# A change to a kernel

A Trainium2 kernel in Tile for eight cores. Each change is traced through the code before it is run; then its result is given, and at the end why.

## The inputs

From the reference program:

~~~python
D_MODEL = 1024
BATCH = 1
SEQ = 1024
DEPTH = 2
D_MIX = D_MODEL
GLA_HEADS = 4
GLA_WIDTH = D_MIX // 2
GLA_DV = GLA_WIDTH // GLA_HEADS
GLA_DK = GLA_DV // 2
GLA_LOWRANK = 16
GLA_TAU = 16.0
GLA_CHUNK = 64
DIL_HEADS = 4
DIL_WIDTH = D_MIX - GLA_WIDTH
DIL_HD = DIL_WIDTH // DIL_HEADS
DIL_PATTERNS = ((128, 1), (512, 4), (2048, 16))
ROPE_THETA = 10000.0
EPS = 1e-6
IN_SIZES = (GLA_HEADS * GLA_DK, GLA_HEADS * GLA_DK, GLA_WIDTH, GLA_WIDTH, GLA_LOWRANK,
            DIL_WIDTH, DIL_WIDTH, DIL_WIDTH, DIL_WIDTH)
IN_COLS = sum(IN_SIZES)
kernel_name = "hybrid_gla_dilated_parallel_heads"
_drawn_inputs = setup_float32
def setup_float32(seed: int = 0) -> dict:
    key = jax.random.key(0)
    ks = jax.random.split(key, 14)
    f = jnp.float32
    nrm = lambda k, shape, s: jax.random.normal(k, shape, f) * s
    return {
        "x": nrm(ks[0], (BATCH, SEQ, D_MODEL), 1.0),
        "c": nrm(ks[1], (BATCH, D_MODEL), 1.0),
        "w_ada": nrm(ks[2], (DEPTH, D_MODEL, 3 * D_MODEL), D_MODEL ** -0.5),
        "b_ada": nrm(ks[3], (DEPTH, 3 * D_MODEL), 0.02),
        "g_pre": 1.0 + nrm(ks[4], (DEPTH, D_MODEL), 0.02),
        "w_in": nrm(ks[5], (DEPTH, D_MODEL, IN_COLS), D_MODEL ** -0.5),
        "w_gate_up": nrm(ks[6], (DEPTH, GLA_LOWRANK, GLA_HEADS * GLA_DK), GLA_LOWRANK ** -0.5),
        "b_gate_up": nrm(ks[7], (DEPTH, GLA_HEADS * GLA_DK), 0.1),
        "g_gla": 1.0 + nrm(ks[8], (DEPTH, GLA_WIDTH), 0.02),
        "g_dil": 1.0 + nrm(ks[9], (DEPTH, DIL_WIDTH), 0.02),
        "w_out": nrm(ks[10], (DEPTH, D_MIX, D_MODEL), D_MIX ** -0.5),
        "g_post": 1.0 + nrm(ks[11], (DEPTH, D_MODEL), 0.02),
    }
def setup_float32(seed=0):
    import zlib
    import numpy as np
    out = dict(_drawn_inputs(seed))
    spreads = {}
    factors = {'g_gla': 4.886, 'g_dil': 5.12, 'g_post': 3.809}
    for name, (base, spread) in spreads.items():
        noise = np.random.default_rng([zlib.crc32(name.encode()), seed]).standard_normal(out[name].shape)
        drawn = base * np.exp(spread * noise) if base else spread * noise
        out[name] = __import__('jax').numpy.asarray(drawn.astype(out[name].dtype))
    for name, factor in factors.items():
        out[name] = (out[name] * factor).astype(out[name].dtype)
    return out
def setup_inputs():
    return {k: jnp.asarray(v).astype(jnp.bfloat16) for k, v in setup_float32(0).items()}
~~~

## The kernel

This version passes the check below. Lines that stand in the diff are not repeated here, as marked.

~~~python
import contextlib
import numpy as np
import ml_dtypes
import concourse.bass as bass
from concourse import mybir
BF = mybir.dt.bfloat16
F32 = mybir.dt.float32
ACT = mybir.ActivationFunctionType
ALU = mybir.AluOpType
AX = mybir.AxisListType
GROUPS = [list(range(8))]
EPS = 1e-6
NEG = -1e30
def input_shard_spec():
    r8 = ("core_a", "core_b", "hbm")
    return {
        "x": (None, r8, None),
        "w_ada": (None, None, r8),
        "b_ada": (None, r8),
    }
def make_tables():
    n = np.arange(128)
    u, tm = n // 64, n % 64
    same = u[:, None] == u[None, :]
    le = tm[:, None] <= tm[None, :]
    tb = (same & le) / 16.0
    te = (same & ~le) / 16.0
    ind = np.stack([(u == 0), (u == 1)], 1) / 16.0
    amask = (same & le).astype(np.float32)
    ident = np.eye(128)
    rot = np.zeros((128, 128))
    for m in range(64):
        rot[m + 64, m] = -1.0
        rot[m, m + 64] = 1.0
    ones = np.ones((128, 128))
    mean = np.full((128, 128), 1.0 / 128.0)
    q = np.arange(128)[:, None]
    k = np.arange(128)[None, :]
    own_add, own_c = [], []
    for dl in (3, 2, 1, 0):
        d = 128 * dl + q - k
        c = ((d >= 0) & (d <= 64)).astype(int) + ((d >= 0) & (d <= 256) & (d % 2 == 0)) + ((d >= 0) & (d % 8 == 0))
        own_add.append(np.where(c > 0, 0.0, NEG))
        own_c.append(c.T.astype(np.float32))
    own_c += [np.ones((128, 128)), np.ones((128, 128))]
    oth = []
    for s in range(2):
        row = []
        for dl in (1, 0):
            dist = 2 * (128 * dl + q - k) + 2 * s - 1
            row.append(np.where((dist >= 0) & (dist <= 128), 0.0, NEG))
        oth.append(np.concatenate(row, 1))
    cst = np.concatenate([tb, -tb, te, ind, amask, ident, rot, ones, mean] + own_add + own_c, 1)
    f = 10000.0 ** (-np.arange(0, 128, 2, dtype=np.float64) / 128.0)
    cs = np.zeros((2, 128, 1024))
    for par in range(2):
        ang = np.concatenate([f, f])[:, None] * (2 * np.arange(512) + par)[None, :]
        cs[par, :, :512] = np.cos(ang)
        cs[par, :, 512:] = np.sin(ang)
    b = ml_dtypes.bfloat16
    return cst.astype(b), np.stack(oth, 0).astype(b), cs.astype(b)
O_TB, O_NB, O_TE, O_IND = 0, 128, 256, 384
O_AM = 386
O_ID = O_AM + 128
O_ROT = O_ID + 128
O_ONE = O_ROT + 128
O_MEAN = O_ONE + 128
O_ADD = O_MEAN + 128
O_C = O_ADD + 512
O_END = O_C + 768
def kernel(tc, ins, outs):
    nc = tc.nc
    x_d, out_d = ins["x"], outs[0]
    cst_np, oth_np, cs_np = make_tables()
    idn_d = nc.inline_tensor(np.eye(128).astype(ml_dtypes.bfloat16), name="idn_tab")
    cst_d = nc.inline_tensor(cst_np, name="cst_tab")
    oth_d = nc.inline_tensor(oth_np, name="oth_tab")
    cs_d = nc.inline_tensor(cs_np, name="cs_tab")
    flag_d = nc.inline_tensor(np.stack([np.zeros((128, 1)), np.ones((128, 1))]).astype(np.float32), name="flag_tab")
    pid = nc.partition_id()
    s_ = pid % 2
    h_ = pid // 2
    half_ = pid // 4
    with contextlib.ExitStack() as es:
        es.enter_context(nc.allow_low_precision("bf16 compute"))
        es.enter_context(nc.allow_non_contiguous_dma("small vectors"))
        P1 = es.enter_context(tc.sbuf_pool(name="p1", bufs=1))
        P2 = es.enter_context(tc.sbuf_pool(name="p2", bufs=1))
        P3 = es.enter_context(tc.sbuf_pool(name="p3", bufs=2))
        PB = es.enter_context(tc.psum_pool(name="pb", bufs=2))
        PS = es.enter_context(tc.psum_pool(name="ps", bufs=4))
        def ps(dt=F32):
            return PS.tile([128, 512 if dt == F32 else 1024], dt, name="bank")
        def ps2():
            return PB.tile([128, 1024], F32, name="wide")
        nc.scalar.preload_act_table_set("natural_log_exp_and_others")
        modT = [P1.tile([128, 8, 3], F32, name=f"modT{l}") for l in range(2)]
        hP = [[P1.tile([128, 2, 8, 128], BF, name=f"hP{l}_{i}") for i in range(4)] for l in range(2)]
        stR = [P1.tile([64, 8, 128], BF, name=f"stR{l}") for l in range(2)]
        rg = [P1.tile([128, 8, 128], BF, name=f"rg{l}") for l in range(2)]
        rd = [P1.tile([128, 8, 64], BF, name=f"rd{l}") for l in range(2)]
# ... lines 102 to 108 stand in the diff
        csr = P1.tile([128, 2, 1024], BF, name="csr")
        oth = P1.tile([128, 256], BF, name="oth")
        flag = P1.tile([128, 1], F32, name="flag")
        W = [P1.tile([128, 8, 960], BF, name=f"W{l}") for l in range(2)]
        wlr = [P1.tile([128, 8, 16], BF, name=f"wlr{l}") for l in range(2)]
        wup = [P1.tile([16, 64], BF, name=f"wup{l}") for l in range(2)]
        bgz = [P1.tile([128, 64], BF, name=f"bgz{l}") for l in range(2)]
        wo = [P1.tile([128, 8, 1024], BF, name=f"wo{l}", tag="wo") for l in range(2)]
# ... lines 117 to 122 stand in the diff
        nc.vector.memset(dd[:, 0:1], 1.0)
        for l in range(2):
            nc.vector.memset(bgz[l][:], 0.0)
        SEG = {"q": (0, 0, 64), "k": (64, 256, 64), "v": (192, 512, 128), "z": (320, 1024, 128),
               "K": (576, 2064, 128), "Q": (448, 1552, 128), "V": (704, 2576, 128), "Z": (832, 3088, 128)}
        def load_seg(eng, l, names):
            wv = ins["w_in"][l].rearrange("(k p) c -> p k c", p=128)
            for nm in names:
                dst, off, n = SEG[nm]
                eng.dma_start(out=W[l][:, :, dst:dst + n], in_=wv[:, :, bass.ds(h_ * n + off, n)])
        def load_lr(eng, l):
            wv = ins["w_in"][l].rearrange("(k p) c -> p k c", p=128)
            eng.dma_start(out=wlr[l][:], in_=wv[:, :, 1536:1552])
# ... lines 136 to 171 stand in the diff
            sem = sems.pop(0)
            inc = cc.remote_dma_broadcast_einops(dst, src, remote_sem=sem, **kw)
            cc.wait_inc(sem, inc, acquire=[dst])
        def rstd_of(ss, n, name):
            t = P2.tile([128, 1], F32, name=name + "_a")
            nc.scalar.activation(t[:], ss, ACT.Ln, scale=1.0 / n, bias=epst[:])
            o = P2.tile([128, 1], F32, name=name + "_b")
# ... lines 179 to 187 stand in the diff
        r = P1.tile([128, 8], F32, name="c_r")
# ... lines 189 to 194 stand in the diff
            for m in range(3):
                for k in range(8):
# ... lines 197 to 203 stand in the diff
            nc.vector.scalar_tensor_tensor(gs[:], mt[:, 8:16], 1.0, VT[:, 8 + 8 * l:16 + 8 * l], ALU.add, ALU.mult)
            mods[l] = (mt, gs)
# ... lines 206 to 212 stand in the diff
            for hf in range(2):
                pg = ps()
                for d in range(4):
                    nc.tensor.matmul(pg[:, d * 128:(d + 1) * 128], ggx[:, hf * 4 + d, :], ident, start=True, stop=True)
                nc.scalar.copy(ggb[:, hf * 512:(hf + 1) * 512], pg[:])
            return ggb
        def fold_gate(l):
            plr = ps(BF)
            for k in range(8):
                nc.tensor.transpose(plr[0:16, k * 128:(k + 1) * 128], wlr[l][:, k, :], ident)
            lrT = P2.tile([16, 1024], BF, name="lrT")
            nc.vector.tensor_copy(lrT[:], plr[0:16, 0:1024])
            pwz = ps()
            for k in range(8):
                nc.tensor.matmul(pwz[:, k * 64:(k + 1) * 64], lrT[:, k * 128:(k + 1) * 128], wup[l][:], start=True, stop=True)
            nc.vector.tensor_copy(W[l][:, :, 128:192], pwz[:].rearrange("p (k c) -> p k c", k=8))
        def send_h(l, xbf, rs):
            mt, gs = mods[l]
            dg = P2.tile([128, 128], BF, name="dg")
# ... lines 232 to 246 stand in the diff
            nc.scalar.activation(e[:], e[:], ACT.Ln, bias=1.0)
            r = P2.tile([128, 512], BF, name="sg_r")
            nc.scalar.activation(r[:], e[:], ACT.Exp, scale=-1.0)
            zg = P2.tile([128, 512], BF, name=name, tag=name)
            nc.vector.scalar_tensor_tensor(zg[:], pz[:], g, r[:], ALU.mult, ALU.mult)
            return zg
        def layer(l, xt, last, hook):
            w = W[l]
            def hk(k):
                return hP[l][k // 2][:, k % 2]
            def own(k):
                return hk(k).rearrange("p r (j q) -> p (r j) q", q=2)[:, :, bass.ds(s_, 1)].rearrange("p a q -> p (a q)")
# ... lines 259 to 274 stand in the diff
            nc.scalar.activation(la_a[:], pgv[:, :, 128:192], ACT.Abs)
            la_e = P2.tile([128, 4, 64], F32, name="la_e")
            nc.scalar.activation(la_e[:], la_a[:], ACT.Exp, scale=-1.0)
            la_l = P2.tile([128, 4, 64], F32, name="la_l")
# ... lines 279 to 313 stand in the diff
                nc.tensor.matmul(pcs[0:64, u * 512 + t * 128:u * 512 + (t + 1) * 128], kend[64 * u:64 * u + 64, t, :],
                                 gv[64 * u:64 * u + 64, t, :], start=True, stop=True)
            Sf = P2.tile([64, 8, 128], F32, name="Sf")
            Sb = P2.tile([64, 8, 128], BF, name="Sb")
            def cs_of(n):
                return pcs[0:64, (n % 2) * 512 + (n // 2) * 128:(n % 2) * 512 + (n // 2 + 1) * 128]
            nc.vector.tensor_copy(Sf[:, 0, :], cs_of(0))
# ... lines 321 to 328 stand in the diff
            qeT = P2.tile([64, 512], BF, name="qeT")
# ... lines 330 to 341 stand in the diff
                o = P2.tile([128, 512], BF, name=f"roped{i}")
                if i == 0:
                    nc.scalar.mul(o[:], pr[:], 128.0 ** -0.5)
                else:
# ... lines 346 to 377 stand in the diff
                q_b = qT[:, b * 128:(b + 1) * 128]
                nc.tensor.matmul(sc_[:, 512 - no:512], q_b, kO[:, 0:no], start=True, stop=False)
                nc.tensor.matmul(sc_[:, 512 - no:512], ident, cst[:, O_ADD + 512 - no:O_ADD + 512], start=False, stop=True)
                nc.tensor.matmul(sc_[:, 512:512 + nx], q_b, kX[:, no - nx:no], start=True, stop=False)
                nc.tensor.matmul(sc_[:, 512:512 + nx], ident, oth[:, 256 - nx:256], start=False, stop=True)
                nm = P3.tile([128, 1], F32, name="nm")
                nc.vector.tensor_reduce(nm[:], sc_[:, 512 - no:512 + nx], AX.X, ALU.max, negate=True)
                pr = P3.tile([128, 768], BF, name="prob")
                nc.scalar.activation(pr[:, 0:no + nx], sc_[:, 512 - no:512 + nx], ACT.Exp, bias=nm[:])
                return pr
            def weigh(b, pr):
                nch = b + 1 + (2 if b else 1)
                pt = ps(BF)
                for j in range(nch):
                    nc.tensor.transpose(pt[:, j * 128:(j + 1) * 128], pr[:, j * 128:(j + 1) * 128], ident)
                pT = P3.tile([128, 768], BF, name="pT")
                c0 = O_C + 128 * (3 - b)
                nc.vector.tensor_tensor(pT[:, 0:nch * 128], pt[:, 0:nch * 128], cst[:, c0:c0 + nch * 128], ALU.mult)
                return pT
            def pv(b, pT, pO, pD, c):
                nch = b + 1 + (2 if b else 1)
                for j in range(nch):
                    vt = vr[:, 0, j, :] if j <= b else vr[:, 1, b - (nch - 1 - j), :]
                    nc.tensor.matmul(pO[:, c:c + 128], vt, pT[:, j * 128:(j + 1) * 128], start=(j == 0), stop=(j == nch - 1))
                for j in range(nch):
                    nc.tensor.matmul(pD[:, c:c + 128], onesm, pT[:, j * 128:(j + 1) * 128], start=(j == 0), stop=(j == nch - 1))
            yd = P1.tile([128, 8, 64], BF, name=f"yd{l}", tag="yd")
            ydf = yd[:].rearrange("p a b -> p (a b)")
            def finish(b0, pOD):
                c = slice(b0 * 128, b0 * 128 + 256)
                sqd = P3.tile([128, 256], BF, name="sqd")
                nc.scalar.activation(sqd[:], pOD[:, 0:256], ACT.Square)
                ed = P3.tile([128, 256], F32, name="ed")
                nc.scalar.activation(ed[:], pOD[:, 256:512], ACT.Square, scale=EPS ** 0.5)
                pmd = ps()
                nc.tensor.matmul(pmd[:, 0:256], meanm, sqd[:], start=True, stop=True)
                ozd = P3.tile([128, 256], BF, name="ozd")
                nc.vector.tensor_tensor(ozd[:], pOD[:, 0:256], zgD[:, c], ALU.mult)
                nc.vector.tensor_tensor(ed[:], pmd[:, 0:256], ed[:], ALU.add)
                nc.scalar.activation(ed[:], ed[:], ACT.Ln)
                rzd = P3.tile([128, 256], BF, name="rzd")
                nc.scalar.activation(rzd[:], ed[:], ACT.Exp, scale=-0.5)
# ... lines 420 to 429 stand in the diff
            for n in range(1, 8):
                nc.tensor.matmul(po[:, n * 64:(n + 1) * 64], Sb[:, n - 1, :], qeT[:, n * 64:(n + 1) * 64], start=False, stop=False)
            nc.tensor.matmul(po[:], stR[l][:, bass.ds(h_ * 2, 1), :].rearrange("p a f -> p (a f)"),
                             qdT[:].rearrange("p n i -> p (n i)"), start=False, stop=True)
            sq = P2.tile([128, 512], BF, name="sq")
            nc.scalar.activation(sq[:], po[:], ACT.Square)
            oz = P2.tile([128, 512], BF, name="oz")
            nc.vector.tensor_tensor(oz[:], po[:], zgG[:], ALU.mult)
            pm = ps()
            nc.tensor.matmul(pm[:], meanm, sq[:], start=True, stop=True)
            pOD1 = ps()
            pv(3, pT3, pOD1[:, 0:256], pOD1[:, 256:512], 128)
            pT2 = weigh(2, pr2)
            pr0 = scores(0)
            rl = P2.tile([128, 512], F32, name="rl")
            nc.scalar.activation(rl[:], pm[:], ACT.Ln, bias=epst[:])
            rr = P2.tile([128, 512], BF, name="rr")
            nc.scalar.activation(rr[:], rl[:], ACT.Exp, scale=-0.5)
            yg = P1.tile([128, 2, 512], BF, name=f"yg{l}", tag="yg")
            nc.vector.tensor_tensor(yg[:, 0, :], oz[:], rr[:], ALU.mult)
            nc.vector.tensor_tensor(yg[:, 1, :], oz[:], rr[:], ALU.mult)
            bcast(rg[l][:], yg[:].rearrange("p a (t f) -> p (a t) f", t=4), rearrange="R p S f -> S p R f")
            pv(2, pT2, pOD1[:, 0:256], pOD1[:, 256:512], 0)
            pT1 = weigh(1, pr1)
            finish(2, pOD1)
            pOD0 = ps()
            pv(1, pT1, pOD0[:, 0:256], pOD0[:, 256:512], 128)
            pT0 = weigh(0, pr0)
            pv(0, pT0, pOD0[:, 0:256], pOD0[:, 256:512], 0)
            finish(0, pOD0)
            bcast(rd[l][:], yd[:], rearrange="R p S f -> S p R f")
# ... lines 461 to 488 stand in the diff
                cs = slice(hf * 512, (hf + 1) * 512)
                nc.vector.scalar_tensor_tensor(xn[:, cs], uu[:, cs], rs[:], xt[:, cs], ALU.mult, ALU.add)
# ... lines 491 to 522 stand in the diff
            eng.dma_start(out=ov[:, :, hf * 512:(hf + 1) * 512], in_=fin[hf][:])
~~~

## The check

Each version is built for the chip and then run in the instruction-level simulator with its race detector on. The run must end, and the outputs must be finite and agree with the reference within bounds. A version can fail by a data race, a semaphore race, a deadlock, NaN or inf, wrong values, a read of memory that it has not written, or a refusal by the build. The simulator fills memory that was never written with NaN and refuses most reads of bytes that still belong to an earlier tile. Tile gives a tile its slot at its first write; tiles of one tag take their slots in the order in which the code first writes them, while other ready work may be reordered; a deadlock over slots is found when the kernel is built.

## Change 1, to the kernel above

~~~diff
--- before.py
+++ after.py
@@ -102,7 +102,8 @@
         fin = [P1.tile([128, 8, 512], BF, name=f"fin{i}") for i in range(2)]
         shared = [t[:] for t in (modT + hP[0] + hP[1] + stR + rg + rd + fin)]
         xb = P1.tile([128, 1024], BF, name="xb")
-        vec = P1.tile([50, 128], BF, name="vec")
+        vecA = P1.tile([30, 128], BF, name="vecA")
+        vecB = P1.tile([20, 128], BF, name="vecB")
         idn = P1.tile([128, 128], BF, name="idn")
         wa = [P1.tile([128, 8, 384], BF, name=f"wa{l}", tag="wa") for l in range(2)]
         cst = P1.tile([128, O_END], BF, name="cst")
@@ -117,6 +118,8 @@
         gate_t = [P1.tile([128, 4], BF, name=f"gate_t{l}") for l in range(2)]
         epst = P1.tile([128, 1], F32, name="epst")
         nc.vector.memset(epst[:], EPS)
+        warm = P1.tile([128, 512], BF, name="warm")
+        nc.vector.memset(warm[:], 0.0)
         zero8 = P1.tile([64, 8], F32, name="zero8")
         nc.vector.memset(zero8[:], 0.0)
         dd = P1.tile([64, 9], F32, name="dd")
@@ -136,36 +139,42 @@
             eng.dma_start(out=wup[l][:], in_=ins["w_gate_up"][l][:, bass.ds(h_ * 64, 64)])
             eng.dma_start(out=bgz[l][0:1, :], in_=ins["b_gate_up"][l:l + 1, bass.ds(h_ * 64, 64)])
         nc.sync.dma_start(out=xb[:], in_=x_d[0])
-        nc.scalar.dma_start(out=vec[0:8, :], in_=ins["c"][0].rearrange("(k p) -> k p", p=128))
+        nc.scalar.dma_start(out=vecA[0:8, :], in_=ins["c"][0].rearrange("(k p) -> k p", p=128))
         nc.sync.dma_start(out=idn[:], in_=idn_d[:, :])
-        nc.scalar.dma_start(out=vec[8:24, :], in_=ins["g_pre"].rearrange("l (k p) -> (l k) p", p=128))
-        nc.scalar.dma_start(out=vec[40:46, :], in_=ins["b_ada"].rearrange("l (k p) -> (l k) p", p=128))
+        nc.scalar.dma_start(out=vecA[8:24, :], in_=ins["g_pre"].rearrange("l (k p) -> (l k) p", p=128))
+        nc.scalar.dma_start(out=vecA[24:30, :], in_=ins["b_ada"].rearrange("l (k p) -> (l k) p", p=128))
         nc.sync.dma_start(out=wa[0][:], in_=ins["w_ada"][0].rearrange("(k p) c -> p k c", p=128))
-        nc.sync.dma_start(out=vec[24:40, :], in_=ins["g_post"].rearrange("l (k p) -> (l k) p", p=128))
-        nc.sync.dma_start(out=vec[46:48, :], in_=ins["g_gla"][:, bass.ds(h_ * 128, 128)])
-        nc.sync.dma_start(out=vec[48:50, :], in_=ins["g_dil"][:, bass.ds(h_ * 128, 128)])
         load_lr(nc.sync, 0)
         load_seg(nc.sync, 0, "qkv")
-        def late_loads():
-            load_seg(nc.scalar, 0, "K")
-            nc.scalar.dma_start(out=cst[:, 0:O_ADD], in_=cst_d[:, 0:O_ADD])
-            load_seg(nc.scalar, 0, "Qz")
-            nc.scalar.dma_start(out=csr[:, 0, :], in_=cs_d[bass.ds(s_, 1), :, :].rearrange("a p n -> p (a n)"))
-            nc.scalar.dma_start(out=csr[:, 1, :], in_=cs_d[bass.ds(1 - s_, 1), :, :].rearrange("a p n -> p (a n)"))
-            nc.scalar.dma_start(out=flag[:], in_=flag_d[bass.ds(s_, 1), :, :].rearrange("a p n -> p (a n)"))
-            load_seg(nc.scalar, 0, "ZV")
-            nc.scalar.dma_start(out=oth[:], in_=oth_d[bass.ds(s_, 1), :, :].rearrange("a p n -> p (a n)"))
-            nc.scalar.dma_start(out=cst[:, O_ADD:O_END], in_=cst_d[:, O_ADD:O_END])
+        nc.sync.dma_start(out=vecB[0:16, :], in_=ins["g_post"].rearrange("l (k p) -> (l k) p", p=128))
+        nc.sync.dma_start(out=vecB[16:18, :], in_=ins["g_gla"][:, bass.ds(h_ * 128, 128)])
+        nc.sync.dma_start(out=vecB[18:20, :], in_=ins["g_dil"][:, bass.ds(h_ * 128, 128)])
+        def after(dst, src):
+            nc.gpsimd.tensor_copy(dst, src)
+        def late_loads(src):
+            after(W[0][0:1, 0, 320:960], src[0:1, 0:640])
+            load_seg(nc.sync, 0, "K")
+            nc.sync.dma_start(out=cst[:, 0:O_ADD], in_=cst_d[:, 0:O_ADD])
+            load_seg(nc.sync, 0, "Qz")
+            nc.sync.dma_start(out=csr[:, 0, :], in_=cs_d[bass.ds(s_, 1), :, :].rearrange("a p n -> p (a n)"))
+            nc.sync.dma_start(out=csr[:, 1, :], in_=cs_d[bass.ds(1 - s_, 1), :, :].rearrange("a p n -> p (a n)"))
+            nc.sync.dma_start(out=flag[:], in_=flag_d[bass.ds(s_, 1), :, :].rearrange("a p n -> p (a n)"))
+            load_seg(nc.sync, 0, "ZV")
+            nc.sync.dma_start(out=oth[:], in_=oth_d[bass.ds(s_, 1), :, :].rearrange("a p n -> p (a n)"))
+            nc.sync.dma_start(out=cst[:, O_ADD:O_END], in_=cst_d[:, O_ADD:O_END])
         def prefetch(l):
-            nc.sync.dma_start(out=gate_t[l][:], in_=hP[l][3][:, 1, 7, 0:4])
+            after(wo[l][0:1, 0, 0:4], hP[l][3][0:1, 1, 7, 0:4])
             nc.sync.dma_start(out=wo[l][:], in_=ins["w_out"][l].rearrange("(k p) c -> p k c", p=128))
             if l == 0:
                 nc.sync.dma_start(out=wa[1][:], in_=ins["w_ada"][1].rearrange("(k p) c -> p k c", p=128))
                 load_lr(nc.sync, 1)
                 load_seg(nc.sync, 1, "qkvKQzZV")
         ident = idn[:]
-        onesm = cst[:, O_ONE:O_ONE + 128]
-        meanm = cst[:, O_MEAN:O_MEAN + 128]
+        om = P1.tile([128, 256], BF, name="om")
+        nc.vector.memset(om[:, 0:128], 1.0)
+        nc.vector.memset(om[:, 128:256], 1.0 / 128.0)
+        onesm = om[:, 0:128]
+        meanm = om[:, 128:256]
         cc = es.enter_context(tc.collective(replica_groups=GROUPS, shared_outs=shared, sems=18))
         sems = list(cc.sems)
         def bcast(dst, src, **kw):
@@ -179,9 +188,9 @@
             nc.scalar.activation(o[:], t[:], ACT.Exp, scale=-0.5)
             return o
         pv0 = ps(BF)
-        nc.tensor.transpose(pv0[:, 0:50], vec[:], idn[0:50, 0:50])
+        nc.tensor.transpose(pv0[:, 0:30], vecA[:], idn[0:30, 0:30])
         VT = P1.tile([128, 50], F32, name="VT")
-        nc.vector.tensor_copy(VT[:], pv0[:, 0:50])
+        nc.vector.tensor_copy(VT[:, 0:30], pv0[:, 0:30])
         e = P1.tile([128, 8], F32, name="c_e")
         nc.scalar.activation(e[:], VT[:, 0:8], ACT.Exp, scale=-1.0)
         nc.scalar.activation(e[:], e[:], ACT.Ln, bias=1.0)
@@ -189,6 +198,10 @@
         nc.scalar.activation(r[:], e[:], ACT.Exp, scale=-1.0)
         sc = P1.tile([128, 8], BF, name="c_s")
         nc.vector.tensor_tensor(sc[:], VT[:, 0:8], r[:], ALU.mult)
+        def vec_late():
+            pv1 = ps(BF)
+            nc.tensor.transpose(pv1[:, 0:20], vecB[:], idn[0:20, 0:20])
+            nc.vector.tensor_copy(VT[:, 30:50], pv1[:, 0:20])
         mods = {}
         def modulation(l):
             pm = ps()
@@ -197,7 +210,7 @@
                     nc.tensor.matmul(pm[:, m:m + 1], wa[l][:, k, m * 128:(m + 1) * 128], sc[:, k:k + 1],
                                      start=(k == 0), stop=(k == 7))
             mm = P1.tile([128, 3], F32, name=f"mod_mine{l}")
-            nc.vector.tensor_tensor(mm[:], pm[:, 0:3], VT[:, 40 + 3 * l:43 + 3 * l], ALU.add)
+            nc.vector.tensor_tensor(mm[:], pm[:, 0:3], VT[:, 24 + 3 * l:27 + 3 * l], ALU.add)
             bcast(modT[l][:], mm[:], repeat="R p f -> S p R f")
             mt = modT[l][:].rearrange("p a b -> p (a b)")
             gs = P1.tile([128, 8], F32, name=f"gs{l}")
@@ -206,7 +219,7 @@
         def gate_bcast(l):
             mt = mods[l][0]
             ggc = P1.tile([128, 8], BF, name=f"ggc{l}")
-            nc.vector.tensor_tensor(ggc[:], mt[:, 16:24], VT[:, 24 + 8 * l:32 + 8 * l], ALU.mult)
+            nc.vector.tensor_tensor(ggc[:], mt[:, 16:24], VT[:, 30 + 8 * l:38 + 8 * l], ALU.mult)
             ggx = P2.tile([128, 8, 128], BF, name="ggx", tag="hn")
             nc.gpsimd.tensor_copy(ggx[:], ggc[:].unsqueeze(2).to_broadcast([128, 8, 128]))
             ggb = P1.tile([128, 1024], BF, name=f"ggb{l}", tag="ggb")
@@ -232,15 +245,21 @@
             nc.vector.tensor_scalar(dg[:], ident, rs[:], None, ALU.mult)
             hm = P1.tile([128, 8, 128], BF, name=f"hm{l}", tag="hm")
             for i in range(4):
-                pt = ps()
                 for kk in range(2):
                     k = 2 * i + kk
-                    nc.tensor.matmul(pt[:, kk * 128:(kk + 1) * 128], xbf[:, k * 128:(k + 1) * 128], dg[:], start=True, stop=True)
-                nc.scalar.activation(hm[:, 2 * i, :], pt[:, 0:128], ACT.Identity,
-                                     bias=mt[:, 2 * i:2 * i + 1], scale=gs[:, 2 * i:2 * i + 1])
-                nc.vector.tensor_scalar(hm[:, 2 * i + 1, :], pt[:, 128:256], gs[:, 2 * i + 1:2 * i + 2],
-                                        mt[:, 2 * i + 1:2 * i + 2], ALU.mult, ALU.add)
+                    pt = ps()
+                    nc.tensor.matmul(pt[:, 0:128], xbf[:, k * 128:(k + 1) * 128], dg[:], start=True, stop=True)
+                    if kk == 0:
+                        nc.scalar.activation(hm[:, k, :], pt[:, 0:128], ACT.Identity,
+                                             bias=mt[:, k:k + 1], scale=gs[:, k:k + 1])
+                    else:
+                        nc.vector.tensor_scalar(hm[:, k, :], pt[:, 0:128], gs[:, k:k + 1], mt[:, k:k + 1], ALU.mult, ALU.add)
                 bcast(hP[l][i][:], hm[:, 2 * i:2 * i + 2, :], repeat="R p k f -> S p k R f")
+            return hm
+        def keep_busy(n):
+            pw = ps()
+            for _ in range(n):
+                nc.tensor.matmul(pw[:], ident, warm[:], start=True, stop=True)
         def silu_gate(pz, g, name):
             e = P2.tile([128, 512], F32, name="sg_e")
             nc.scalar.activation(e[:], pz[:], ACT.Exp, scale=-1.0)
@@ -259,16 +278,12 @@
             pg = ps2()
             pgv = pg[:].rearrange("p (t c) -> p t c", t=4)
             gvp = ps()
-            pk = ps2()
             for k in range(8):
                 for t in range(4):
                     lh = hk(k)[:, bass.ds(4 * s_ + t, 1), :].rearrange("p a f -> p (a f)")
                     nc.tensor.matmul(pgv[:, t, 0:192], lh, w[:, k, 0:192], start=(k == 0 and t % 2 == 0), stop=False)
                     nc.tensor.matmul(gvp[:, t * 128:(t + 1) * 128], lh, w[:, k, 192:320],
                                      start=(k == 0 and t == 0), stop=(k == 7 and t == 3))
-                for hf in range(2):
-                    nc.tensor.matmul(pk[:, hf * 512:(hf + 1) * 512], w[:, k, 576:704], hk(k)[:, 4 * hf:4 * hf + 4, :],
-                                     start=(k == 0), stop=(k == 7))
             for t in range(4):
                 nc.tensor.matmul(pgv[:, t, 128:192], onesm, bgz[l][:], start=False, stop=(t % 2 == 1))
             la_a = P2.tile([128, 4, 64], F32, name="la_a")
@@ -279,35 +294,37 @@
             nc.scalar.activation(la_l[:], la_e[:], ACT.Ln, bias=1.0)
             la = P2.tile([128, 4, 64], BF, name="la")
             nc.vector.scalar_tensor_tensor(la[:], pgv[:, :, 128:192], 0.0, la_l[:], ALU.min, ALU.subtract)
-            kb = P2.tile([128, 2, 512], BF, name="kb")
-            pkv = pk[:].rearrange("p (a q) -> p a q", q=2)
-            for rel, par in ((0, s_), (1, 1 - s_)):
-                nc.scalar.copy(kb[:, rel, :], pkv[:, :, bass.ds(par, 1)].rearrange("p a q -> p (a q)"))
-            pq = ps()
-            for k in range(8):
-                nc.tensor.matmul(pq[:], w[:, k, 448:576], own(k), start=(k == 0), stop=(k == 7))
-            pe = ps2()
-            for i, o in enumerate((O_TB, O_NB, O_TE)):
-                nc.tensor.matmul(pe[:, i * 256:(i + 1) * 256], cst[:, o:o + 128], la[:].rearrange("p t c -> p (t c)"),
-                                 start=True, stop=True)
-            E = P2.tile([128, 3, 4, 64], F32, name="E")
-            nc.scalar.activation(E[:].rearrange("p i t c -> p (i t c)"), pe[:, 0:768], ACT.Exp)
-            pbl = ps()
-            for t in range(4):
-                nc.tensor.matmul(pbl[0:64, 2 * t:2 * t + 2], la[:, t, :], cst[:, O_IND:O_IND + 2], start=True, stop=True)
-            nc.scalar.activation(dd[:, 1:9], pbl[0:64, 0:8], ACT.Exp)
             gv = P2.tile([128, 4, 128], BF, name="gv")
             nc.vector.tensor_copy(gv[:].rearrange("p t c -> p (t c)"), gvp[:])
+            pk = ps2()
+            for hf in range(2):
+                for k in range(8):
+                    nc.tensor.matmul(pk[:, hf * 512:(hf + 1) * 512], w[:, k, 576:704], hk(k)[:, 4 * hf:4 * hf + 4, :],
+                                     start=(k == 0), stop=(k == 7))
+            pe0 = ps()
+            for i, o in enumerate((O_TB, O_NB)):
+                nc.tensor.matmul(pe0[:, i * 256:(i + 1) * 256], cst[:, o:o + 128], la[:].rearrange("p t c -> p (t c)"),
+                                 start=True, stop=True)
+            pe1 = ps()
+            nc.tensor.matmul(pe1[:, 0:256], cst[:, O_TE:O_TE + 128], la[:].rearrange("p t c -> p (t c)"), start=True, stop=True)
+            for t in range(4):
+                nc.tensor.matmul(pe1[0:64, 256 + 2 * t:258 + 2 * t], la[:, t, :], cst[:, O_IND:O_IND + 2], start=True, stop=True)
+            E = P2.tile([128, 3, 4, 64], F32, name="E")
+            nc.scalar.activation(E[:, 2].rearrange("p t c -> p (t c)"), pe1[:, 0:256], ACT.Exp)
+            nc.scalar.activation(E[:, 0:2].rearrange("p i t c -> p (i t c)"), pe0[:], ACT.Exp)
+            nc.scalar.activation(dd[:, 1:9], pe1[0:64, 256:264], ACT.Exp)
             kend = P2.tile([128, 4, 64], BF, name="kend")
             nc.vector.tensor_tensor(kend[:], pgv[:, :, 64:128], E[:, 2], ALU.mult)
             qke = P2.tile([128, 4, 2, 64], BF, name="qke")
             nc.vector.tensor_tensor(qke[:], pgv[:, :, 0:128].rearrange("p t (i c) -> p t i c", i=2),
                                     E[:, 0:2].rearrange("p i t c -> p t i c"), ALU.mult)
-            qb = P2.tile([128, 512], BF, name="qb")
-            nc.scalar.copy(qb[:], pq[:])
-            pzg = ps()
+            pq = ps()
             for k in range(8):
-                nc.tensor.matmul(pzg[:], w[:, k, 320:448], hk(k)[:, bass.ds(4 * s_, 4), :], start=(k == 0), stop=(k == 7))
+                nc.tensor.matmul(pq[:], w[:, k, 448:576], own(k), start=(k == 0), stop=(k == 7))
+            kb = P2.tile([128, 2, 512], BF, name="kb")
+            pkv = pk[:].rearrange("p (a q) -> p a q", q=2)
+            for rel, par in ((0, s_), (1, 1 - s_)):
+                nc.scalar.copy(kb[:, rel, :], pkv[:, :, bass.ds(par, 1)].rearrange("p a q -> p (a q)"))
             pcs = ps2()
             for n in range(8):
                 t, u = n // 2, n % 2
@@ -321,8 +338,8 @@
             for n in range(1, 8):
                 o = Sb[:, 7, :] if n == 7 else Sf[:, n, :]
                 nc.vector.scalar_tensor_tensor(o, Sf[:, n - 1, :], dd[:, n + 1:n + 2], cs_of(n), ALU.mult, ALU.add)
+            bcast(stR[l][:], Sb[:, 7, :], repeat="R p f -> S p R f")
             nc.gpsimd.tensor_copy(Sb[:, 0:7, :], Sf[:, 0:7, :])
-            bcast(stR[l][:], Sb[:, 7, :], repeat="R p f -> S p R f")
             ptq = ps(BF)
             for t in range(4):
                 nc.tensor.transpose(ptq[:, t * 128:(t + 1) * 128], qke[:, t].rearrange("p i c -> p (i c)"), ident)
@@ -330,12 +347,20 @@
             nc.scalar.mul(qeT[:], ptq[0:64, 0:512], 0.125)
             keT = P2.tile([64, 512], BF, name="keT")
             nc.vector.tensor_copy(keT[:], ptq[64:128, 0:512])
-            roped = []
-            for i, (src, rel) in enumerate(((qb[:], 0), (kb[:, 0, :], 0), (kb[:, 1, :], 1))):
-                ra = P3.tile([128, 512], BF, name="ra")
-                rc = P3.tile([128, 512], BF, name="rc")
+            qb = P2.tile([128, 512], BF, name="qb")
+            nc.scalar.copy(qb[:], pq[:])
+            rin = []
+            for src, rel in ((qb[:], 0), (kb[:, 0, :], 0), (kb[:, 1, :], 1)):
+                ra = P3.tile([128, 512], BF, name="ra", bufs=3)
+                rc = P3.tile([128, 512], BF, name="rc", bufs=3)
                 nc.vector.tensor_tensor(ra[:], src, csr[:, rel, 0:512], ALU.mult)
                 nc.vector.tensor_tensor(rc[:], src, csr[:, rel, 512:1024], ALU.mult)
+                rin.append((ra, rc))
+            pzg = ps()
+            for k in range(8):
+                nc.tensor.matmul(pzg[:], w[:, k, 320:448], hk(k)[:, bass.ds(4 * s_, 4), :], start=(k == 0), stop=(k == 7))
+            roped = []
+            for i, (ra, rc) in enumerate(rin):
                 pr = ps()
                 nc.tensor.matmul(pr[:], ident, ra[:], start=True, stop=False)
                 nc.tensor.matmul(pr[:], cst[:, O_ROT:O_ROT + 128], rc[:], start=False, stop=True)
@@ -346,32 +371,13 @@
                     nc.scalar.copy(o[:], pr[:])
                 roped.append(o)
             qT, kO, kX = roped
+            pA = ps()
+            for t in range(4):
+                nc.tensor.matmul(pA[:, t * 128:(t + 1) * 128], keT[:, t * 128:(t + 1) * 128], qeT[:, t * 128:(t + 1) * 128], start=True, stop=True)
             zgG = silu_gate(pzg, VT[:, 46 + l:47 + l], "zgG")
             pzd = ps()
             for k in range(8):
                 nc.tensor.matmul(pzd[:], w[:, k, 832:960], own(k), start=(k == 0), stop=(k == 7))
-            pA = ps()
-            for t in range(4):
-                nc.tensor.matmul(pA[:, t * 128:(t + 1) * 128], keT[:, t * 128:(t + 1) * 128], qeT[:, t * 128:(t + 1) * 128], start=True, stop=True)
-            AT = P2.tile([128, 4, 128], BF, name="AT")
-            nc.vector.tensor_tensor(AT[:], pA[:].rearrange("p (t i) -> p t i", t=4),
-                                    cst[:, O_AM:O_AM + 128].unsqueeze(1).to_broadcast([128, 4, 128]), ALU.mult)
-            D = P2.tile([64, 8], F32, name="D")
-            nc.vector.tensor_tensor_scan(D[:], dd[:, 0:8], zero8[:], flag[0:64, :], ALU.mult, ALU.add)
-            qdT = P2.tile([64, 8, 64], BF, name="qdT")
-            nc.vector.tensor_tensor(qdT[:], qeT[:].rearrange("p (n i) -> p n i", n=8),
-                                    D[:].unsqueeze(2).to_broadcast([64, 8, 64]), ALU.mult)
-            pv_ = ps2()
-            for j in range(8):
-                b, p = j // 2, j % 2
-                for k in range(8):
-                    lh = hk(k)[:, 2 * b:2 * b + 2, :].rearrange("p r (j q) -> p (r j) q", q=2)[:, :, p]
-                    nc.tensor.matmul(pv_[:, j * 128:(j + 1) * 128], lh, w[:, k, 704:832], start=(k == 0), stop=(k == 7))
-            vr = P2.tile([128, 2, 4, 128], BF, name="vr")
-            vv = pv_[:].rearrange("p (b q f) -> p b q f", b=4, q=2)
-            def v_evac():
-                for rel, par in ((0, s_), (1, 1 - s_)):
-                    nc.vector.tensor_copy(vr[:, rel], vv[:, :, bass.ds(par, 1), :].rearrange("p b q f -> p (b q) f"))
             def scores(b):
                 no, nx = 128 * (b + 1), (256 if b else 128)
                 sc_ = ps2()
@@ -420,10 +426,29 @@
                 nc.vector.tensor_tensor(ydf[:, c], ozd[:], rzd[:], ALU.mult)
             pr3 = scores(3)
             pr2 = scores(2)
-            v_evac()
+            zgD = silu_gate(pzd, VT[:, 48 + l:49 + l], "zgD")
+            AT = P2.tile([128, 4, 128], BF, name="AT")
+            nc.vector.tensor_tensor(AT[:], pA[:].rearrange("p (t i) -> p t i", t=4),
+                                    cst[:, O_AM:O_AM + 128].unsqueeze(1).to_broadcast([128, 4, 128]), ALU.mult)
+            D = P2.tile([64, 8], F32, name="D")
+            nc.vector.tensor_tensor_scan(D[:], dd[:, 0:8], zero8[:], flag[0:64, :], ALU.mult, ALU.add)
+            qdT = P2.tile([64, 8, 64], BF, name="qdT")
+            nc.gpsimd.tensor_tensor(qdT[:], qeT[:].rearrange("p (n i) -> p n i", n=8),
+                                    D[:].unsqueeze(2).to_broadcast([64, 8, 64]), ALU.mult)
+            vr = P2.tile([128, 2, 4, 128], BF, name="vr")
+            for bp in range(2):
+                pv_ = ps()
+                for j in range(4):
+                    b, p = 2 * bp + j // 2, j % 2
+                    for k in range(8):
+                        lh = hk(k)[:, 2 * b:2 * b + 2, :].rearrange("p r (j q) -> p (r j) q", q=2)[:, :, p]
+                        nc.tensor.matmul(pv_[:, j * 128:(j + 1) * 128], lh, w[:, k, 704:832], start=(k == 0), stop=(k == 7))
+                vv = pv_[:].rearrange("p (b q f) -> p b q f", b=2, q=2)
+                for rel, par in ((0, s_), (1, 1 - s_)):
+                    nc.vector.tensor_copy(vr[:, rel, 2 * bp:2 * bp + 2, :],
+                                          vv[:, :, bass.ds(par, 1), :].rearrange("p b q f -> p (b q) f"))
             pT3 = weigh(3, pr3)
             pr1 = scores(1)
-            zgD = silu_gate(pzd, VT[:, 48 + l:49 + l], "zgD")
             po = ps()
             for t in range(4):
                 nc.tensor.matmul(po[:, t * 128:(t + 1) * 128], gv[:, t, :], AT[:, t, :], start=(t == 0), stop=False)
@@ -461,28 +486,32 @@
             hook()
             ggb = gate_bcast(l)
             yT = P1.tile([128, 4, 128], BF, name=f"yT{l}", tag="yT")
-            pout = ps2()
+            po2 = [ps() for _ in range(2)]
             for e in range(4):
                 lh = rg[l][:, bass.ds(2 * e + half_, 1), :].rearrange("p a f -> p (a f)")
                 for hf in range(2):
-                    nc.tensor.matmul(pout[:, hf * 512:(hf + 1) * 512], lh, wo[l][:, e, hf * 512:(hf + 1) * 512],
-                                     start=(e == 0), stop=False)
+                    nc.tensor.matmul(po2[hf][:], lh, wo[l][:, e, hf * 512:(hf + 1) * 512], start=(e == 0), stop=False)
             for h in range(4):
                 nc.vector.tensor_copy(yT[:, h, :].rearrange("p (j q) -> p q j", q=2), rd[l][:, 2 * h:2 * h + 2, :])
             for hf in range(2):
                 for h in range(4):
-                    nc.tensor.matmul(pout[:, hf * 512:(hf + 1) * 512], yT[:, h, :], wo[l][:, 4 + h, hf * 512:(hf + 1) * 512],
-                                     start=False, stop=(h == 3))
+                    nc.tensor.matmul(po2[hf][:], yT[:, h, :], wo[l][:, 4 + h, hf * 512:(hf + 1) * 512], start=False, stop=(h == 3))
+            def rstd2(s2, name):
+                b0 = P2.tile([128, 1], F32, name=name + "_c")
+                nc.vector.tensor_scalar(b0[:], s2[:, 0:1], 1.0 / 1024.0, EPS, ALU.mult, ALU.add)
+                t = P2.tile([128, 1], F32, name=name + "_a")
+                nc.scalar.activation(t[:], s2[:, 1:2], ACT.Ln, scale=1.0 / 1024.0, bias=b0[:])
+                o = P2.tile([128, 1], F32, name=name + "_b")
+                nc.scalar.activation(o[:], t[:], ACT.Exp, scale=-0.5)
+                return o
             s2 = P2.tile([128, 2], F32, name="s2")
-            junk = P2.tile([128, 512], BF, name="junk")
             uu = P2.tile([128, 1024], F32, name="uu")
             for hf in range(2):
                 cs = slice(hf * 512, (hf + 1) * 512)
-                nc.scalar.activation(junk[:], pout[:, cs], ACT.Square, accum_out=s2[:, hf:hf + 1])
-                nc.vector.tensor_tensor(uu[:, cs], pout[:, cs], ggb[:, cs], ALU.mult)
-            s1 = P2.tile([128, 1], F32, name="s1")
-            nc.vector.tensor_tensor(s1[:], s2[:, 0:1], s2[:, 1:2], ALU.add)
-            rs = rstd_of(s1[:], 1024.0, "post")
+                junk = P3.tile([128, 512], BF, name="junk")
+                nc.scalar.activation(junk[:], po2[hf][:], ACT.Square, accum_out=s2[:, hf:hf + 1])
+                nc.vector.tensor_tensor(uu[:, cs], po2[hf][:], ggb[:, cs], ALU.mult)
+            rs = rstd2(s2, "post")
             xn = P1.tile([128, 1024], BF, name=f"xn{l}", tag="xn")
             sx2 = P2.tile([128, 2], F32, name="sx2")
             for hf in range(2):
@@ -491,32 +520,40 @@
                 if last:
                     bcast(fin[hf][:], xn[:, cs], repeat="R p f -> S p R f")
                 else:
+                    junk = P3.tile([128, 512], BF, name="junk")
                     nc.scalar.activation(junk[:], xn[:, cs], ACT.Square, accum_out=sx2[:, hf:hf + 1])
             if last:
                 return None
-            sn = P2.tile([128, 1], F32, name="sn")
-            nc.vector.tensor_tensor(sn[:], sx2[:, 0:1], sx2[:, 1:2], ALU.add)
-            rs2 = rstd_of(sn[:], 1024.0, "pre")
+            keep_busy(6)
+            rs2 = rstd2(sx2, "pre")
             send_h(l + 1, xn, rs2)
+            keep_busy(10)
             x1 = P1.tile([128, 1024], F32, name="x1")
             nc.gpsimd.tensor_tensor(x1[:], uu[:], rs[:].to_broadcast([128, 1024]), ALU.mult)
             nc.gpsimd.tensor_tensor(x1[:], x1[:], xt, ALU.add)
             return x1
-        ss0 = P1.tile([128, 1], F32, name="ss0")
+        ss0 = P1.tile([128, 2], F32, name="ss0")
         junk0 = P2.tile([128, 1024], BF, name="junk0", tag="hn")
-        nc.scalar.activation(junk0[:], xb[:], ACT.Square, accum_out=ss0[:])
-        rs0 = rstd_of(ss0[:], 1024.0, "pre")
+        nc.scalar.activation(junk0[:, 0:512], xb[:, 0:512], ACT.Square, accum_out=ss0[:, 0:1])
+        nc.vector.scalar_tensor_tensor(junk0[:, 512:1024], xb[:, 512:1024], 1.0, xb[:, 512:1024], ALU.mult, ALU.mult,
+                                       accum_out=ss0[:, 1:2])
+        ss1 = P1.tile([128, 1], F32, name="ss1")
+        nc.vector.tensor_tensor(ss1[:], ss0[:, 0:1], ss0[:, 1:2], ALU.add)
+        rs0 = rstd_of(ss1[:], 1024.0, "pre")
         modulation(0)
-        send_h(0, xb, rs0)
-        late_loads()
+        hm = send_h(0, xb, rs0)
+        late_loads(hm[:].rearrange("p a b -> p (a b)")[:, 384:1024])
         fold_gate(0)
+        vec_late()
+        keep_busy(8)
         prefetch(0)
         def hook0():
             modulation(1)
             fold_gate(1)
-        x1 = layer(0, xb[:], False, hook0)
-        prefetch(1)
-        layer(1, x1[:], True, lambda: None)
+        with tc.manual_schedule(engines={mybir.EngineType.PE}):
+            x1 = layer(0, xb[:], False, hook0)
+            prefetch(1)
+            layer(1, x1[:], True, lambda: None)
         ov = out_d[0].rearrange("(r p) d -> p r d", p=128)
         for hf in range(2):
             eng = nc.sync if hf == 0 else nc.scalar
~~~

### Trace

1. Hunks in diff order.
   - `vec` [50,128] becomes `vecA` [30,128] and `vecB` [20,128]. New `warm` [128,512].
   - Late loads move from the scalar to the sync queue behind a gpsimd copy (`after`). The prefetch gate becomes a gpsimd copy into `wo`.
   - `onesm`/`meanm` become memset tiles in `om`. The `VT` fill is split and its columns renumbered.
   - `send_h` takes one bank per k and returns `hm`. New `keep_busy`.
   - The layer front is reordered: `pk` after the gate sums, `pe` split into `pe0`/`pe1`, and `pbl` folded into `pe1`.
   - The `stR` broadcast moves before the gpsimd copy. `ra`/`rc` get bufs=3, and `pzg`, `pA`, `zgD`, `AT`, `D`, `qdT`, `vr` move. `qdT` goes to gpsimd, and `pv_` becomes two one-bank tiles.
   - `pout` becomes `po2`; new `rstd2`; `junk` moves to P3. The first sum of squares is split over two engines, and PE gets a manual schedule.

2. Vector rows. Is every column under its new number?
   - `vecA`: c in 0-7, g_pre in 8-23, b_ada in 24-29 (2×384/128 = 6 rows). `modulation` reads `VT[:, 24 + 3 * l:27 + 3 * l]`, which is 24-26 and 27-29.
   - `vecB` lands at `VT[:, 30:50]`: g_post 30-45, g_gla 46-47, g_dil 48-49. `gate_bcast` reads 30+8l, and `silu_gate` reads 46+l and 48+l.
   - `vec_late()` precedes `layer`, so the first reads of 30-49 follow the write. Transposed widths 30 and 20 are even, so the 2-byte PSUM pairing rule in the Trainium skill's PSUM page is met.

3. `after(W[0][0:1, 0, 320:960], src[0:1, 0:640])`. `src` is `hm` flattened, 384:1024, so 640 bf16 against 640, all of it written by the eight evacuations. Columns 320-959 cover z, Q, K, V and Z, so each later segment DMA overwrites part of the copy. Tile orders DMA after copy as a write after a write, and no stray value remains because each load covers its full segment. The operands are SBUF, which GpSimd may touch.

4. Can the gates form a cycle? The prefetch copy waits for `hP[l][3]`, which every core broadcasts in `send_h` before it.
   - The sync queue then runs late loads, `wo[0]`, `wa[1]` and layer 1 weights. `wa[1]` shares a slot with `wa[0]`, read only in `modulation(0)`, which is earlier.
   - For l=1 the gpsimd copy also waits for `wo[0]` to be released by the output matmuls of layer 0, which are earlier and need nothing from this copy. The two `x1` gpsimd operations precede it.
   - `gate_t` is left unwritten and unread. No cycle.

5. `om`: 1.0 and 1/128 are exact in bf16, so the bias sum with `bgz` (row 0 only) and the mean matmuls keep their values. `cst` is read only for the masks and for O_TB to O_ROT, all within the two loads.

6. PSUM banks. PB holds 2×2 banks and PS holds 4, eight in all. PE now follows code order, so slot waits must end without later PE work. PS first:
   - `gvp` is freed by the `gv` copy. `pe0`, `pe1`, `pq` fill the other three slots. `ptq` takes `gvp`'s.
   - `pzg` takes `pe0`'s or `pe1`'s, freed by ScalarE exponentials. Three `pr` tiles use the other of those two slots and the slots freed by `qb` and by `qeT`/`keT`.
   - Then `pzg`, `pA`, `pzd` are live; `zgG` frees the first, and `AT` and `zgD` the others. Two `pv_` tiles fit, then `pt` for `weigh(3)` after any evacuation.
   - `po` is freed by `sq` and `oz`, before `pm` can even run. Then `pm`, `pOD1`, `pt`, `pmd`, `pOD0` follow with at most four held.
   - At the end two `po2` tiles follow the hook's and `gate_bcast`'s banks, and `send_h` cycles eight. No evacuation waits for later PE work.

7. PB: `pg`, then `pk`. `pcs` needs `pg` or `pk` back, `pg` after `kend` and `qke`, and its own operand `kend` is already later than that. `scores(3)` and `scores(2)` need `pk` (freed by `kb`) and `pcs` (freed by the state scan); both happen without later matmuls. `scores(1)` waits only for an Exp.

8. SBUF tags under the fixed PE order. `prob` has two slots: pr3 and pr2, and pr1 needs pr3's release by `weigh(3)`, placed before `scores(1)`; pr0 needs `weigh(2)`, placed before `scores(0)`. `pT1` needs `pT3` released by `pv(3)`, which is earlier. All three `ra`/`rc` pairs are written before any rotation matmul, and `bufs=3` provides exactly three; two would have stalled PE behind `pzg` only, but the question closes anyway.

9. Accumulation bits.
   - `pe1` gets five complete start/stop matmuls in one bank; `start` clears bits, not data, per the Trainium skill's PSUM page, so columns 0-255 stay readable.
   - Each `pv_` bank runs four groups one after another, each finished before the next opens. `po2[hf]` has one group per bank, with starts at e=0 and the last stop at h=3; interleaving hf is harmless since the banks differ.
   - `pgv` keeps one start per bank (t=0, t=2).
   - `keep_busy` writes `pw` repeatedly from PE alone, and nobody reads it.

10. Values.
   - `vr`: bp=1, j=3 gives b=3, p=1 at columns 384-511; `vv` with b=2, q=2 maps that to local b=1, q=1, stored in `vr[:, rel, 3]`. Correct.
   - `E[:, 0:2]` has 512 elements against `pe0`. `dd[:, 1:9]` takes eight columns, 256-263.
   - `rstd2` gives Ln(s1/1024 + s0/1024 + EPS), the same quantity as before.
   - `bcast(stR...)` reads only `Sb[:, 7, :]`, written by the n=7 step; the gpsimd copy writes 0-6.

11. Operand legality. `qdT` on gpsimd reads `qeT` and `D`, both SBUF. The new DVE op squares `xb[:, 512:1024]`, one quadrant, into fp32 `ss0[:, 1:2]`. Does its `accum_out` add? The Trainium skill does not say which reduction this form uses; the use requires a sum, and a product would give wrong values. This stays a small open risk. ScalarE writes the other column and `ss1` adds both.

12. SBUF bytes per partition.
   - P1 large tiles: W 30720, wo 16384, hP 32768, stR+rg+rd 10240, fin 16384, xb 2048, vecA/B 512, idn 256, wa 6144, cst 4612, csr 4096, oth 512, hm 2048, yd 1024, yg 2048, xn 2048, x1 4096, ggb 2048, yT 1024, warm 1024, om 512, wlr/wup/bgz 1024: 141572, about 142.5 thousand with small vectors.
   - P2 is about 46.6 thousand (uu, Sf 4096 each, E 3072, the rest 2048 or less). P3: ra/rc 6144, prob and pT 6144, ed 2048, junk 2048, sqd/ozd/rzd 3072, so 19456.
   - Total near 208.7 thousand, against about 212,800. It fits, by about 4 KB.

13. Semaphores: broadcasts are still 2+8+2+2+2+2 = 18 against `sems=18`, each with its own.

14. Weighing. No failing line was found. The riskiest new access is the gpsimd copy into `W[0]` before the late DMAs, closed by the full overwrite of each segment. The remaining doubts are the tight space, `accum_out`'s reduction and the builder's treatment of `manual_schedule`. The forecast is a pass.

Verdict before the run: it passes the check (chance of passing: 84 in 100).

### Result

The version passed the check.

## Why change 1 passed

A near version read memory that it had not written, or went out of bounds:

~~~text
concourse.bass_interp.WorkerFailure: Worker process crashed during simulation: 1 (exit code 1), 2 (exit code 1), 3 (exit code 1), 4 (exit code 1), 5 (exit code 1), 6 (exit code 1), 7 (exit code 1), 8 (exit code 1)
Worker 1 raised RuntimeError: Attempt to read data for sbuf tensor VT_187 (id: 48) accessed memory that's uninitialized
(The other workers' errors are in this exception's `raised`, and on stderr.)
~~~

From that version to this one:

~~~diff
--- before.py
+++ after.py
@@ -171,6 +171,9 @@
                 load_seg(nc.sync, 1, "qkvKQzZV")
         ident = idn[:]
-        onesm = cst[:, O_ONE:O_ONE + 128]
-        meanm = cst[:, O_MEAN:O_MEAN + 128]
+        om = P1.tile([128, 256], BF, name="om")
+        nc.vector.memset(om[:, 0:128], 1.0)
+        nc.vector.memset(om[:, 128:256], 1.0 / 128.0)
+        onesm = om[:, 0:128]
+        meanm = om[:, 128:256]
         cc = es.enter_context(tc.collective(replica_groups=GROUPS, shared_outs=shared, sems=18))
         sems = list(cc.sems)
@@ -542,8 +545,8 @@
         late_loads(hm[:].rearrange("p a b -> p (a b)")[:, 384:1024])
         fold_gate(0)
+        vec_late()
         keep_busy(8)
         prefetch(0)
         def hook0():
-            vec_late()
             modulation(1)
             fold_gate(1)
~~~

The weak point is the split of one vector load into `vecA` and `vecB`. Columns 30-49 of `VT` are no longer filled by the first copy, `nc.vector.tensor_copy(VT[:, 0:30], pv0[:, 0:30])`, but only inside `vec_late()` by `nc.vector.tensor_copy(VT[:, 30:50], pv1[:, 0:20])`. The first reader in code order is in `layer(0, ...)`: `zgG = silu_gate(pzg, VT[:, 46 + l:47 + l], "zgG")`, and then `zgD` with `VT[:, 48 + l:49 + l]`. Tile derives dependencies from the traced order, so the writer must be traced first. Here `vec_late()` is called after `fold_gate(0)`, before `layer`, and the read waits for it.

In the near version the call stood inside `hook0`. `layer` runs `hook()` just before `gate_bcast(l)`, long after both `silu_gate` calls. The message, "sbuf tensor VT_187 ... accessed memory that's uninitialized", fits that: likely the `zgG` read of column 46, since the message names no instruction. `gate_bcast` would still have been served there, as it follows the hook.

The deciding rule, that a read needs an earlier traced write, comes from the code and the message. The near version also read `onesm` and `meanm` from `cst`; nothing in the message concerns those.

On a chip. No chip run of this version is shown, and a pass in the simulator leaves that open.

The trace in hindsight. The forecast was right. Step 2 decided it: "`vec_late()` precedes `layer`, so the first reads of 30-49 follow the write".

Two reasons in the trace are false, though neither changes the outcome. Step 6 says that `po` is freed "before `pm` can even run": the `pm` matmul needs only `sq`, while `oz` also reads `po`. Step 7 says that `kend` is "already later" than the release of `pg`: `qke`, traced after `kend`, still reads `pg`. In both cases the remaining reader needs no later PE work, so the slot still comes free. Step 4 matches the code, and the P1 items that step 12 lists do sum to 141572.

Step 11 left the reduction of `accum_out` open; the pass settles that it gives the needed sum in the simulator. The space doubt and the `manual_schedule` doubt are settled for the build as well. Step 12 gives the "small vectors" and P2 sizes only roughly.

To carry over. When a load or fill is split and part of it deferred, list every reader of the deferred columns in code order, including readers before a hook inside a later function, and check that the deferred write is traced before the first.
